# A change to a kernel

A Trainium2 kernel in Tile. Each change is traced through the code before it is run; then its result is given, and at the end why.

## The inputs

From the reference program:

~~~python
D_MODEL = 1024
BATCH = 1
SEQ = 4096
DEPTH = 1
HEAD_DIM = 64
SB_HEADS = 8
SW_HEADS = 8
SW_KV_HEADS = 2
SB_WIDTH = SB_HEADS * HEAD_DIM
SW_WIDTH = SW_HEADS * HEAD_DIM
SW_KV_WIDTH = SW_KV_HEADS * HEAD_DIM
MIX_WIDTH = SB_WIDTH + SW_WIDTH
WINDOW = 128
BLOCK = 128
RMS_EPS = 1e-6
NEG_INF = -1e30
IN_SPLIT_SIZES = (SB_WIDTH, SB_WIDTH, SB_WIDTH, SB_WIDTH, SW_WIDTH, SW_KV_WIDTH, SW_KV_WIDTH, SW_WIDTH)
IN_WIDTH = 4 * SB_WIDTH + 2 * SW_WIDTH + 2 * SW_KV_WIDTH
kernel_name = "hymba_stickbreak_swa_sink_adaln"
_drawn_inputs = setup_inputs
def setup_inputs(seed: int = 0) -> dict:
    key = jax.random.key(seed)
    ks = jax.random.split(key, 11)
    D = D_MODEL
    x = jax.random.normal(ks[0], (BATCH, SEQ, D), jnp.float32)
    c = jax.random.normal(ks[1], (BATCH, D), jnp.float32)
    w_ada = jax.random.normal(ks[2], (DEPTH, D, 3 * D), jnp.float32) * (0.5 * D ** -0.5)
    b_ada = jax.random.normal(ks[3], (DEPTH, 3 * D), jnp.float32) * 0.01
    norm_g = 1.0 + 0.01 * jax.random.normal(ks[4], (DEPTH, D), jnp.float32)
    w_in = jax.random.normal(ks[5], (DEPTH, D, IN_WIDTH), jnp.float32) * (D ** -0.5)
    sinks = jax.random.normal(ks[6], (DEPTH, SW_HEADS), jnp.float32) * 0.5
    w_out = jax.random.normal(ks[7], (DEPTH, MIX_WIDTH, D), jnp.float32) * (MIX_WIDTH ** -0.5)
    final_g = 1.0 + 0.01 * jax.random.normal(ks[8], (D,), jnp.float32)
    return {"x": x, "c": c, "w_ada": w_ada, "b_ada": b_ada, "norm_g": norm_g,
            "w_in": w_in, "sinks": sinks, "w_out": w_out, "final_g": final_g}
def setup_inputs(seed=0):
    import zlib
    import numpy as np
    out = dict(_drawn_inputs(seed))
    spreads = {}
    factors = {'b_ada': 8.0, 'norm_g': 8.0, 'sinks': 200.0, 'final_g': 200.0}
    for name, (base, spread) in spreads.items():
        noise = np.random.default_rng([zlib.crc32(name.encode()), seed]).standard_normal(out[name].shape)
        drawn = base * np.exp(spread * noise) if base else spread * noise
        out[name] = __import__('jax').numpy.asarray(drawn.astype(out[name].dtype))
    for name, factor in factors.items():
        out[name] = (out[name] * factor).astype(out[name].dtype)
    return out
~~~

## The kernel

This version passes the check below.

~~~python
from contextlib import ExitStack
import concourse.bass as bass
import concourse.tile as tile
from concourse import mybir
from concourse._compat import with_exitstack
F32 = mybir.dt.float32
F16 = mybir.dt.float16
BF16 = mybir.dt.bfloat16
I32 = mybir.dt.int32
AF = mybir.ActivationFunctionType
ALU = mybir.AluOpType
PSUM = bass.MemoryType.PSUM
DRAM = bass.MemoryType.DRAM
D = 1024
KD = D // 128
NCH = 26
VCH = (8, 9, 10, 11, 21)
SBQ, SBK, SBV, SBG, SWQ, SWK, SWV, SWG = 0, 4, 8, 12, 16, 20, 21, 22
T = 512
NB = T // 128
EPS = 1e-6
HS = 16.0
WS = 1024.0
PROJ = 1.0 / (HS * WS)
YS = 1.0 / 16.0
OUTS = 1.0 / (YS * WS)
NEG = -1e30
OORD = (4, 5, 6, 7, 0, 1, 2, 3)
TICK = 5200.0
LAG, LAG2, TAIL = 7000.0, 2000.0, 3500.0
PASSES = ((0, 0), (0, 1), (1, 0))
class Ring:
    def __init__(self, pool, n):
        self.pool, self.n, self.at = pool, n, {}
    def tile(self, shape, dtype, tag=None, name=None):
        if tag is None:
            return self.pool.tile(shape, dtype, name=name)
        i = self.at.get(tag, 0)
        self.at[tag] = i + 1
        return self.pool.tile(shape, dtype, tag=f"{tag}{i % self.n}", name=name)
class Kern:
    def __init__(self, tc, x, c, w_ada, b_ada, norm_g, w_in, sinks, w_out, final_g, out):
        self.tc, self.nc = tc, tc.nc
        self.x, self.c, self.w_ada, self.b_ada, self.norm_g = x[0], c, w_ada[0], b_ada, norm_g
        self.w_in, self.sinks, self.w_out, self.final_g, self.out = w_in[0], sinks, w_out[0], final_g, out[0]
        self.S = self.x.shape[0]
        self.NS = self.S // T
        self.general = False
    def open_const(self, ctx):
        tc, nc = self.tc, self.nc
        p = ctx.enter_context(tc.tile_pool(name="const", bufs=1))
        self.const = p
        d = ctx.enter_context(tc.tile_pool(name="dram", bufs=1, space=DRAM))
        self.wsc = {i: d.tile([128, KD, 2, 128], F16, name=f"wsc{i}") for i in range(NCH) if i not in VCH}
        self.ident = p.tile([128, 128], F32, name="ident")
        self.wo = p.tile([128, KD, 2, D], F16, name="wo")
        self.wv = p.tile([128, KD, 2, 640], F16, name="wv")
        self.bias = p.tile([128, 256], BF16, name="bias")
        self.d1 = p.tile([128, 4, 256], BF16, name="d1")
        self.ones = p.tile([128, 1], F32, name="ones")
        self.fg = p.tile([128, D], F32, name="fg")
        self.a16 = p.tile([128, KD], F32, name="a16")
        self.s16 = p.tile([128, KD], F32, name="s16")
        self.sink = p.tile([128, 8], F32, name="sink")
        self.nsink = p.tile([128, 8], F32, name="nsink")
        self.mh = p.tile([128, 1], F32, name="mh")
        self.alive = p.tile([128, 4], F32, name="alive")
    def open_work(self, ctx, sfx, bufs):
        self.P = {}
        for nm, n in bufs.items():
            kw = dict(space=PSUM) if nm in ("mm", "z", "pv") else {}
            self.P[nm] = Ring(ctx.enter_context(self.tc.tile_pool(name=nm + sfx, bufs=1, **kw)), n)
    def f32t(self):
        return self.P["f"].tile([128, D], F32, tag="f", name="f")
    def mm(self):
        return self.P["mm"].tile([128, 512], F32, tag="mm", name="mm")
    def setup_small(self):
        nc = self.nc
        P = self.P
        rows = P["f"].tile([40, 128], F32, tag="f", name="rows")
        nc.sync.dma_start(out=rows[0:8, :], in_=self.c.rearrange("o (k p) -> (o k) p", p=128))
        nc.sync.dma_start(out=rows[8:16, :], in_=self.norm_g.rearrange("o (k p) -> (o k) p", p=128))
        nc.sync.dma_start(out=rows[16:40, :], in_=self.b_ada.rearrange("o (k p) -> (o k) p", p=128))
        nc.gpsimd.memset(self.ident, 0.0)
        nc.gpsimd.affine_select(out=self.ident, in_=self.ident, pattern=[[-1, 128]],
                                compare_op=ALU.not_equal, fill=1.0, base=0, channel_multiplier=1)
        nc.vector.memset(self.mh, -0.5)
        nc.vector.memset(self.ones, 1.0)
        nc.vector.memset(self.alive, 0.0)
        ps = self.mm()
        nc.tensor.transpose(ps[:, 0:40], rows[:, :], self.ident[0:40, 0:40])
        col = self.const.tile([128, 40], F32, name="col")
        nc.vector.tensor_copy(col, ps[:, 0:40])
        cond = self.const.tile([128, KD], F32, name="cond")
        nc.scalar.activation(cond, col[:, 0:8], AF.Sigmoid)
        nc.vector.tensor_tensor(out=cond, in0=cond, in1=col[:, 0:8], op=ALU.mult)
        self.col, self.cond = col, cond
    def mod_part(self, which, k, st):
        nc = self.nc
        acc = self.fg
        ck = self.cond[:, k:k + 1]
        if k == 0:
            nc.vector.tensor_scalar(out=acc, in0=st, scalar1=ck, scalar2=None, op0=ALU.mult)
        else:
            nc.vector.scalar_tensor_tensor(out=acc, in0=st, scalar=ck, in1=acc, op0=ALU.mult, op1=ALU.add)
    def mod_load(self, which, k, st):
        self.nc.sync.dma_start(out=st, in_=self.w_ada[k * 128:(k + 1) * 128, which * D:(which + 1) * D])
    def mod_cols(self, which):
        nc = self.nc
        ps = self.P["pv"].tile([128, 512], F32, tag="pv", name="modps")
        for j in range(KD):
            nc.tensor.matmul(out=ps[:, j:j + 1], lhsT=self.fg[:, j * 128:(j + 1) * 128], rhs=self.ones[:, 0:1],
                             start=True, stop=True)
        mod = self.const.tile([128, KD], F32, name=f"mod{which}")
        o = 16 + which * KD
        nc.vector.tensor_tensor(out=mod, in0=ps[:, 0:KD], in1=self.col[:, o:o + KD], op=ALU.add)
        return mod
    def setup_x0(self):
        nc = self.nc
        stage = self.wo.rearrange("p m e n -> p m (e n)").bitcast(F32)
        xs = [self.x_load(self.x[b * 128:(b + 1) * 128, :]) for b in range(2)]
        for k in range(KD):
            self.mod_load(1, k, stage[:, k])
        xs += [self.x_load(self.x[b * 128:(b + 1) * 128, :]) for b in range(2, NB)]
        xT = self.P["hT"].tile([128, KD, T], F32, tag="hT", name="xT")
        for t in xs[:2]:
            self.x_norm(t)
        self.run_later(9)
        for k in range(KD):
            self.mod_part(1, k, stage[:, k])
            self.mod_load(0, k, stage[:, k])
        for t in xs[2:]:
            self.x_norm(t)
        self.run_later(9)
        scale = self.mod_cols(1)
        nc.vector.tensor_scalar(out=self.a16, in0=scale, scalar1=1.0, scalar2=HS, op0=ALU.add, op1=ALU.mult)
        nc.vector.tensor_tensor(out=self.a16, in0=self.a16, in1=self.col[:, 8:16], op=ALU.mult)
        for k in range(KD):
            ps = self.mm()
            for b in range(NB):
                nc.tensor.transpose(ps[:, b * 128:(b + 1) * 128], xs[b][:, k * 128:(k + 1) * 128], self.ident)
            nc.scalar.activation(xT[:, k, :], ps, AF.Identity, scale=self.a16[:, k:k + 1])
        self.stage_load()
        self.stage_load()
        self.stage_load()
        for k in range(KD):
            self.mod_part(0, k, stage[:, k])
        shift = self.mod_cols(0)
        self.stage_split()
        nc.vector.tensor_scalar(out=self.s16, in0=shift, scalar1=HS, scalar2=None, op0=ALU.mult)
        self.spare = xT
        hT = self.hT[0] = self.P["hT"].tile([128, KD, 2, T], F16, tag="hT", name="hT")
        for k in range(KD):
            nc.scalar.activation(hT[:, k, 0, :], xT[:, k, :], AF.Identity, bias=self.s16[:, k:k + 1])
            nc.vector.scalar_tensor_tensor(out=hT[:, k, 1, :], in0=xT[:, k, :], scalar=self.s16[:, k:k + 1],
                                           in1=hT[:, k, 0, :], op0=ALU.add, op1=ALU.subtract)
    def setup_masks(self):
        nc = self.nc
        nc.sync.dma_start(out=self.sink, in_=self.sinks.to_broadcast([128, 8]))
        nc.vector.tensor_scalar(out=self.nsink, in0=self.sink, scalar1=-1.0, scalar2=None, op0=ALU.mult)
        rel = self.P["y32"].tile([128, 256], F32, tag="y32", name="rel")
        nc.gpsimd.iota(rel, pattern=[[-1, 256]], base=128, channel_multiplier=1,
                       allow_small_or_imprecise_dtypes=True)
        nc.vector.tensor_scalar(out=self.bias, in0=rel, scalar1=-1.0, scalar2=None, op0=ALU.mult)
        nc.gpsimd.affine_select(out=self.bias, in_=self.bias, pattern=[[-1, 256]], compare_op=ALU.is_ge,
                                fill=NEG, base=128, channel_multiplier=1)
        nc.gpsimd.affine_select(out=self.bias, in_=self.bias, pattern=[[1, 256]], compare_op=ALU.is_ge,
                                fill=NEG, base=-1, channel_multiplier=-1)
        nc.gpsimd.memset(self.d1, 1.0)
        nc.gpsimd.affine_select(out=self.d1, in_=self.d1, pattern=[[0, 4], [1, 256]], compare_op=ALU.is_ge,
                                fill=0.0, base=-128, channel_multiplier=-1)
    def setup_wo_items(self):
        nc = self.nc
        st = {}
        def load(i):
            if i >= 2 * KD:
                return
            t = st[i] = self.spare.rearrange("p (a b) t -> p a (b t)", b=2)[:, i % 4, :]
            if i < KD:
                self.mod_load(2, i, t)
            else:
                nc.sync.dma_start(out=t, in_=self.w_out[(i - KD) * 128:(i - KD + 1) * 128, :])
        def gates(i):
            self.mod_part(2, i, st.pop(i))
        def bcast():
            gb = st["gb"] = self.fg
            for k in range(KD):
                sl = gb[:, k * 128:(k + 1) * 128]
                nc.vector.scalar_tensor_tensor(out=sl, in0=self.ident, scalar=self.col[:, 32 + k:33 + k], in1=sl,
                                               op0=ALU.mult, op1=ALU.add)
            ones = self.f32t()[:, 0:128]
            nc.vector.memset(ones, 1.0)
            self.later(5, lambda: spread(ones))
        def spread(ones):
            gb = st["gb"]
            pss = [self.mm(), self.mm()]
            for n in range(2):
                nc.tensor.matmul(out=pss[n], lhsT=ones, rhs=gb[:, n * 512:(n + 1) * 512], start=True, stop=True)
            for n in range(2):
                nc.vector.tensor_scalar(out=gb[:, n * 512:(n + 1) * 512], in0=pss[n], scalar1=WS, scalar2=None,
                                        op0=ALU.mult)
        def wo(i):
            t = st.pop(i)
            m = i - KD
            nc.gpsimd.tensor_tensor(out=t, in0=t, in1=st["gb"], op=ALU.mult)
            nc.scalar.activation(self.wo[:, m, 0, :], t, AF.Copy)
            nc.gpsimd.tensor_tensor(out=self.wo[:, m, 1, :], in0=t, in1=self.wo[:, m, 0, :], op=ALU.subtract)
        def first():
            for i in range(3):
                load(i)
        def step(i):
            load(i + 3)
            gates(i) if i < KD else wo(i)
        out = [(0.0, first)] + [(0.0, lambda i=i: step(i)) for i in range(KD)] + [(0.0, bcast)]
        out += [(0.0, lambda: None)] * 3 + [(0.0, lambda i=i: step(i)) for i in range(KD, 2 * KD)]
        return out + [(0.0, self.load_fg)]
    def stage_load(self):
        if self.spos[0] < len(self.sorder):
            c = self.sorder[self.spos[0]]
            self.spos[0] += 1
            st = self.f32t().rearrange("p (k n) -> p k n", n=128)
            self.nc.sync.dma_start(out=st, in_=self.w_in[:, c * 128:(c + 1) * 128].rearrange("(k p) n -> p k n", p=128))
            self.staged.append(st)
    def stage_split(self):
        nc = self.nc
        if self.spos[1] >= self.spos[0]:
            return
        c = self.sorder[self.spos[1]]
        self.spos[1] += 1
        st = self.staged.pop(0)
        if SBV <= c < SBV + 4:
            dst = self.wv[:, :, :, (c - SBV) * 128:(c - SBV + 1) * 128]
        elif c == SWV:
            dst = self.wv[:, :, :, 512:640]
        else:
            dst = self.wq[(0, c)] = self.P["w"].tile([128, KD, 2, 128], F16, tag="w", name="w")
        nc.scalar.activation(dst[:, :, 0, :], st, AF.Copy, scale=WS)
        nc.vector.scalar_tensor_tensor(out=dst[:, :, 1, :], in0=st, scalar=WS, in1=dst[:, :, 0, :],
                                       op0=ALU.mult, op1=ALU.subtract)
        if c not in VCH:
            nc.sync.dma_start(out=self.wsc[c][:], in_=dst)
    def w_prefetch(self, s, c):
        t = self.wq[(s, c)] = self.P["w"].tile([128, KD, 2, 128], F16, tag="w", name="w")
        self.nc.scalar.dma_start(out=t, in_=self.wsc[c][:])
    def load_fg(self):
        self.nc.sync.dma_start(out=self.fg, in_=self.final_g.unsqueeze(0).to_broadcast([128, D]))
    def rinv(self, ssq):
        nc = self.nc
        r = self.P["sm"].tile([128, 1], F32, tag="r", name="r")
        nc.gpsimd.tensor_scalar(out=r, in0=ssq, scalar1=1.0 / D, scalar2=EPS, op0=ALU.mult, op1=ALU.add)
        nc.gpsimd.tensor_tensor(out=r, in0=r, in1=self.mh, op=ALU.pow)
        return r
    def x_load(self, src):
        xt = self.f32t()
        self.nc.sync.dma_start(out=xt, in_=src)
        return xt
    def ssq(self, xt):
        junk = self.P["h32"].tile([128, D], BF16, tag="h32", name="junk")
        ssq = self.P["sm"].tile([128, 1], F32, tag="ssq", name="ssq")
        self.nc.scalar.activation(junk, xt, AF.Square, accum_out=ssq)
        return self.rinv(ssq)
    def x_norm(self, xt):
        r = self.ssq(xt)
        self.later(2, lambda: self.nc.vector.tensor_scalar(out=xt, in0=xt, scalar1=r, scalar2=None, op0=ALU.mult))
    def later(self, n, fn):
        if self.general:
            fn()
        else:
            self.deferred.append([n, fn])
    def run_later(self, n=1):
        todo = self.deferred
        self.deferred = []
        for d in todo:
            d[0] -= n
            if d[0] <= 0:
                d[1]()
            else:
                self.deferred.append(d)
    def x_items(self, s, row0):
        nc = self.nc
        st = {}
        def load(g):
            for b in (2 * g, 2 * g + 1):
                st[b] = self.x_load(self.x[bass.ds(row0 + b * 128, 128), :])
        def norm(g):
            for b in (2 * g, 2 * g + 1):
                self.x_norm(st[b])
        def tr(g, k):
            if g == 0 and k == 0:
                self.hT[s] = self.P["hT"].tile([128, KD, 2, T], F16, tag="hT", name="hT")
            hT = self.hT[s]
            ps = self.mm()
            for j in range(2):
                for i in range(2):
                    kk = k + j
                    nc.tensor.transpose(ps[:, j * 256 + i * 128: j * 256 + (i + 1) * 128],
                                        st[2 * g + i][:, kk * 128:(kk + 1) * 128], self.ident)
            h = self.P["h32"].tile([128, 2, 256], F32, tag="h32", name="h32")
            for j in range(2):
                kk = k + j
                nc.scalar.activation(h[:, j, :], ps[:, j * 256:(j + 1) * 256], AF.Identity,
                                     bias=self.s16[:, kk:kk + 1], scale=self.a16[:, kk:kk + 1])
            cols = slice(g * 256, (g + 1) * 256)
            nc.vector.tensor_copy(hT[:, k:k + 2, 0, cols], h)
            nc.gpsimd.tensor_tensor(out=hT[:, k:k + 2, 1, cols], in0=h, in1=hT[:, k:k + 2, 0, cols], op=ALU.subtract)
        out = []
        for g in range(2):
            out.append(([(0.0, lambda g=g: load(g))], [(0.0, lambda g=g: norm(g))],
                        [(440.0, lambda g=g, k=k: tr(g, k)) for k in range(0, KD, 2)]))
        return out
    def chunk_items(self, s, c, evac):
        nc = self.nc
        st = {}
        items = []
        def part(k0):
            if k0 == 0:
                st["ps"] = self.mm()
                self.advance_w(s)
            elif k0 == 4 and s == 0 and self.spos[1] < 11:
                self.advance_w(s)
            w, hT, ps = self.wq[(s, c)], self.hT[s], st["ps"]
            for k in range(k0, k0 + 2):
                for i, (a, b) in enumerate(PASSES):
                    nc.tensor.matmul(out=ps, lhsT=w[:, k, a, :], rhs=hT[:, k, b, :],
                                     start=(k == 0 and i == 0), stop=(k == KD - 1 and i == 2))
            if k0 == KD - 2:
                evac(ps)
                del self.wq[(s, c)]
        for k0 in range(0, KD, 2):
            items.append((1300.0, lambda k0=k0: part(k0)))
        return items
    def split_heads(self, ps, dst, scale=(PROJ, PROJ)):
        nc = self.nc
        a, b = scale
        nc.scalar.activation(dst[0:64, 0], ps[0:64], AF.Copy, scale=a)
        nc.scalar.activation(dst[64:128, 1], ps[64:128], AF.Copy, scale=b)
        nc.vector.scalar_tensor_tensor(out=dst[64:128, 0], in0=ps[0:64], scalar=a, in1=dst[0:64, 0],
                                       op0=ALU.mult, op1=ALU.subtract)
        nc.vector.scalar_tensor_tensor(out=dst[0:64, 1], in0=ps[64:128], scalar=b, in1=dst[64:128, 1],
                                       op0=ALU.mult, op1=ALU.subtract)
    def evac_q(self, s, pair):
        def f(ps):
            nc = self.nc
            t = self.P["q"].tile([128, 2, 2, T], F16, tag="q", name="q")
            h = 2 * (pair - 4)
            self.split_heads(ps, t[:, 0], (PROJ, PROJ) if pair < 4 else (PROJ * 2.0 ** (h - 2), PROJ * 2.0 ** (h - 1)))
            nc.sync.dma_start(out=t[0:64, 1], in_=t[64:128, 0])
            nc.sync.dma_start(out=t[64:128, 1], in_=t[0:64, 0])
            self.q[(s, pair)] = t
        return f
    def evac_k(self, s, pair, pool):
        def f(ps):
            t = self.P[pool].tile([128, 2, T], F16, tag=pool, name=pool)
            self.split_heads(ps, t)
            self.k[(s, pair)] = t
        return f
    def evac_g(self, s, pair):
        def f(ps):
            nc = self.nc
            t = self.P["gs"].tile([128, T], F32, tag="gs", name="gs")
            nc.scalar.activation(t, ps, AF.Sigmoid, scale=PROJ)
            nc.vector.scalar_tensor_tensor(out=t, in0=ps, scalar=PROJ * YS / WS, in1=t, op0=ALU.mult, op1=ALU.mult)
            self.g[(s, pair)] = t
        return f
    def v_items(self, s, blk0):
        nc = self.nc
        st = {}
        def evac(ps, tb, cols):
            if tb not in st:
                st[tb] = self.v[blk0 + tb] = self.P["v"].tile([128, 2, 640], F16, tag="v", name="v")
            else:
                self.vready.add(blk0 + tb)
            t = st[tb]
            nc.scalar.activation(t[:, 0, cols], ps, AF.Copy, scale=PROJ)
            nc.vector.scalar_tensor_tensor(out=t[:, 1, cols], in0=ps, scalar=PROJ, in1=t[:, 0, cols],
                                           op0=ALU.mult, op1=ALU.subtract)
        def part(tb, k0):
            if k0 == 0:
                st["ps"] = self.mm()
            hT, ps = self.hT[s], st["ps"]
            for k in range(k0, k0 + 2):
                for i, (b, a) in enumerate(PASSES):
                    nc.tensor.matmul(out=ps, lhsT=hT[:, k, b, tb * 128:(tb + 1) * 128], rhs=self.wv[:, k, a, 0:512],
                                     start=(k == 0 and i == 0), stop=(k == KD - 1 and i == 2))
            if k0 == KD - 2:
                evac(ps, tb, slice(0, 512))
        def shared(tb):
            hT = self.hT[s]
            if tb == 0:
                st["sw"] = self.mm()
            ps = st["sw"][:, tb * 128:(tb + 1) * 128]
            for k in range(KD):
                for i, (b, a) in enumerate(PASSES):
                    nc.tensor.matmul(out=ps, lhsT=hT[:, k, b, tb * 128:(tb + 1) * 128], rhs=self.wv[:, k, a, 512:640],
                                     start=(k == 0 and i == 0), stop=(k == KD - 1 and i == 2))
            if tb == NB - 1:
                for b in range(NB):
                    evac(st["sw"][:, b * 128:(b + 1) * 128], b, slice(512, 640))
        items = []
        for tb in range(NB):
            items.append([(1300.0, lambda tb=tb, k0=k0: part(tb, k0)) for k0 in range(0, KD, 2)])
        items.append([(1350.0, lambda tb=tb: shared(tb)) for tb in range(NB)])
        return items
    def att_s1(self, s, pair, g, st):
        nc = self.nc
        P = self.P
        sw = pair >= 4
        kkey = (s, 4) if sw else (s, pair)
        kt, q = self.k[kkey], self.q[(s, pair)]
        kp = self.kp[4 if sw else pair]
        z = P["z"].tile([128, 4, 256], F32, tag="z", name="z")
        for h in range(2):
            kh = (pair - 4) // 2 if sw else h
            for i in range(2):
                qb = 2 * g + i
                cols = slice(qb * 128, (qb + 1) * 128)
                o = z[:, h * 2 + i, :]
                if qb == 0:
                    for j in range(2):
                        nc.tensor.matmul(out=o[:, 0:128], lhsT=q[:, j, h, cols], rhs=kp[:, kh, :],
                                         start=(j == 0), stop=(j == 1))
                    for j in range(2):
                        nc.tensor.matmul(out=o[:, 128:256], lhsT=q[:, j, h, cols], rhs=kt[:, kh, 0:128],
                                         start=(j == 0), stop=(j == 1))
                else:
                    for j in range(2):
                        nc.tensor.matmul(out=o, lhsT=q[:, j, h, cols], rhs=kt[:, kh, (qb - 1) * 128:(qb + 1) * 128],
                                         start=(j == 0), stop=(j == 1))
        if g == 0 and (not sw or pair == 7):
            nc.sync.dma_start(out=kp, in_=kt[:, :, T - 128:T])
        if not sw:
            nb = P["nb"].tile([128, 4, 256], F32, tag="nb", name="nb")
            be = P["beta"].tile([128, 4, 256], F32, tag="beta", name="beta")
            nc.scalar.activation(nb, z, AF.Sigmoid, scale=-0.125)
            nc.scalar.activation(be, z, AF.Sigmoid, scale=0.125)
            nc.gpsimd.affine_select(out=be[:, :, 128:256], in_=be[:, :, 128:256], pattern=[[0, 4], [-1, 128]],
                                    compare_op=ALU.is_ge, fill=0.0, base=-1, channel_multiplier=1)
            d1 = self.d1.rearrange("p u n -> p (u n)")[:, ::-1]
            nbf = nb.rearrange("p u n -> p (u n)")[:, ::-1]
            nc.vector.tensor_tensor_scan(out=nbf, data0=nbf, data1=d1, initial=1.0, op0=ALU.mult, op1=ALU.max)
            if self.general:
                nc.vector.tensor_copy(self.carry[:, 2 * g:2 * g + 2, 2 * pair:2 * pair + 2].rearrange("p i h -> p h i"),
                                      nb[:, :, 0].rearrange("p (h i) -> p h i", i=2))
            elif s * NB + 2 * g >= 2:
                nc.vector.tensor_tensor(out=self.alive, in0=self.alive, in1=nb[:, :, 0], op=ALU.max)
            nc.vector.tensor_tensor(out=be[:, :, 0:255], in0=be[:, :, 0:255], in1=nb[:, :, 1:256], op=ALU.mult)
            w = be
        else:
            sp = P["nb"].tile([128, 4, 256], F32, tag="nb", name="sp")
            p = P["beta"].tile([128, 4, 256], F32, tag="beta", name="p")
            nm = P["sm"].tile([128, 4], F32, tag="nm", name="nm")
            sm = P["sm"].tile([128, 4], F32, tag="smm", name="smm")
            es = P["sm"].tile([128, 4], F32, tag="es", name="es")
            h0 = (pair - 4) * 2
            first = (s == 0 and g == 0 and not self.general)
            for u in range(4):
                h = h0 + u // 2
                c0 = 128 if (first and u % 2 == 0) else 0
                bias = self.bias0 if (self.general and g == 0 and u % 2 == 0) else self.bias
                nc.vector.tensor_tensor_reduce(out=sp[:, u, c0:256], in0=z[:, u, c0:256], in1=bias[:, c0:256],
                                               scale=-2.0 ** -(h + 1), scalar=self.nsink[:, h:h + 1], op0=ALU.add, op1=ALU.min,
                                               accum_out=nm[:, u:u + 1])
            for u in range(4):
                c0 = 128 if (first and u % 2 == 0) else 0
                if c0:
                    nc.gpsimd.memset(p[:, u, 0:128], 0.0)
                nc.scalar.activation(p[:, u, c0:256], sp[:, u, c0:256], AF.Exp, scale=-1.0, bias=nm[:, u:u + 1],
                                     accum_out=sm[:, u:u + 1])
            sk = self.sink[:, h0:h0 + 2].unsqueeze(2).to_broadcast([128, 2, 2])
            nc.vector.tensor_tensor(out=es.rearrange("p (a b) -> p a b", b=2), in0=nm.rearrange("p (a b) -> p a b", b=2),
                                    in1=sk, op=ALU.add)
            nc.scalar.activation(es, es, AF.Exp)
            nc.vector.tensor_tensor(out=sm, in0=sm, in1=es, op=ALU.add)
            nc.vector.reciprocal(sm, sm)
            for u in range(4):
                nc.gpsimd.tensor_scalar(out=p[:, u, :], in0=p[:, u, :], scalar1=sm[:, u:u + 1], scalar2=1.0,
                                        op0=ALU.mult, op1=ALU.mult)
            w = p
        st["w32"] = w.rearrange("p u n -> p (u n)")
    def split_w(self, st):
        nc = self.nc
        w = st["w32"]
        t = st["w"] = self.P["w16"].tile([128, 2, D], F16, tag="w16", name="w16")
        nc.scalar.activation(t[:, 0], w, AF.Copy, scale=WS)
        nc.vector.scalar_tensor_tensor(out=t[:, 1], in0=w, scalar=WS, in1=t[:, 0], op0=ALU.mult, op1=ALU.subtract)
    def att_s2(self, st):
        wT = st["wT"] = self.P["wT"].tile([128, 2, KD, 128], F16, tag="wT", name="wT")
        for e in range(2):
            self.nc.sync.dma_start_transpose(out=wT[:, e], in_=st["w"][:, e, :])
    def att_s3(self, s, pair, g, st, blk0):
        nc = self.nc
        sw = pair >= 4
        wT = st["wT"].rearrange("p e (h c) n -> p e h (c n)", h=2)
        pv = self.P["pv"].tile([128, 256], F32, tag="pv", name="pv")
        b = blk0 + 2 * g
        for n, (vb, c0, c1, o0) in enumerate(((b, 128, 384, 0), (b - 1, 0, 128, 0), (b + 1, 384, 512, 128))):
            v = self.v[vb]
            for i, (a, e) in enumerate(PASSES):
                for h in range(2):
                    vc = 512 + (pair - 4) // 2 * 64 if sw else pair * 128 + h * 64
                    nc.tensor.matmul(out=pv[h * 64:(h + 1) * 64, o0:o0 + c1 - c0], lhsT=v[:, a, vc:vc + 64],
                                     rhs=wT[:, e, h, c0:c1], start=(n == 0 and i == 0), stop=(n == 2 and i == 2),
                                     skip_group_check=True)
        cols = slice(g * 256, (g + 1) * 256)
        if self.general and not sw:
            nc.vector.tensor_copy(self.acc[:, pair, cols], pv)
            return
        self.gate(s, pair, g, pv)
    def gate(self, s, pair, g, pv):
        nc = self.nc
        if g == 0:
            self.yT[(s, pair)] = self.P["yT"].tile([128, 2, T], F16, tag="yT", name="yT")
        y = self.yT[(s, pair)]
        cols = slice(g * 256, (g + 1) * 256)
        y32 = self.P["y32"].tile([128, 256], F32, tag="y32", name="y32")
        nc.vector.tensor_tensor(out=y32, in0=pv, in1=self.g[(s, pair)][:, cols], op=ALU.mult)
        nc.vector.tensor_copy(y[:, 0, cols], y32)
        nc.gpsimd.tensor_tensor(out=y[:, 1, cols], in0=y32, in1=y[:, 0, cols], op=ALU.subtract)
    def o_items(self, s, tb, row0):
        nc = self.nc
        st = {}
        items = []
        rows = bass.ds(row0 + tb * 128, 128)
        def norm(xt):
            r = self.ssq(xt)
            self.later(2, lambda: store(xt, r))
        def store(xt, r):
            nc.vector.scalar_tensor_tensor(out=xt, in0=xt, scalar=r, in1=self.fg, op0=ALU.mult, op1=ALU.mult)
            nc.sync.dma_start(out=self.out[rows, :], in_=xt)
        def part(n, ms):
            if n == 0 and ms[0] == OORD[0]:
                st["x"] = self.f32t()
                nc.sync.dma_start(out=st["x"], in_=self.x[rows, :])
            if ms[0] == OORD[0]:
                st[n] = self.mm()
            ps = st[n]
            for m in ms:
                y = self.yT[(s, m)]
                for i, (a, b) in enumerate(PASSES):
                    nc.tensor.matmul(out=ps, lhsT=y[:, a, tb * 128:(tb + 1) * 128],
                                     rhs=self.wo[:, m, b, n * 512:(n + 1) * 512],
                                     start=(m == OORD[0] and i == 0), stop=(m == OORD[-1] and i == 2))
            if ms[-1] == OORD[-1]:
                xt = st["x"]
                sl = slice(n * 512, (n + 1) * 512)
                nc.vector.scalar_tensor_tensor(out=xt[:, sl], in0=ps, scalar=OUTS, in1=xt[:, sl],
                                               op0=ALU.mult, op1=ALU.add)
                if n == 1:
                    self.later(1, lambda: norm(xt))
        items = []
        for n in range(2):
            groups = [OORD[0:2], OORD[2:4], OORD[4:6], OORD[6:7], OORD[7:8]]
            items.append([(650.0 * len(ms), lambda n=n, ms=ms: part(n, ms)) for ms in groups])
        return items
    def o_block(self, s, tb, row0):
        return [it for half in self.o_items(s, tb, row0) for it in half]
    def advance_w(self, s):
        if s == 0 and self.spos[1] < len(self.sorder):
            self.stage_load()
            self.stage_split()
        elif s != "G" and self.wpos < len(self.worder):
            self.w_prefetch(*self.worder[self.wpos])
            self.wpos += 1
    def main(self):
        nc = self.nc
        NS = self.NS
        self.hT, self.q, self.k, self.g, self.v, self.yT, self.wq = {}, {}, {}, {}, {}, {}, {}
        self.kp = [self.P["kp"].tile([128, 2, 128], F16, name=f"kp{i}") for i in range(5)]
        order = [SWK] + [SWG + p for p in range(4)] + [SWQ + p for p in range(4)]
        for p in range(4):
            order += [SBK + p, SBQ + p, SBG + p]
        self.worder = [(s, c) for s in range(1, NS) for c in order]
        self.sorder = [SWK, SWG, SWG + 1, SWG + 2, SBV, SWG + 3, SBV + 1, SWQ, SBV + 2, SBV + 3, SWV] + order[6:]
        self.spos, self.staged = [0, 0], []
        self.wpos = 0
        self.vready, self.deferred = {-1}, []
        self.setup_small()
        self.setup_masks()
        for i in range(5):
            nc.gpsimd.memset(self.kp[i], 0.0)
        v0 = self.P["v"].tile([128, 2, 640], F16, tag="v", name="v")
        nc.gpsimd.memset(v0, 0.0)
        self.v[-1] = v0
        self.setup_x0()
        self.stage_load()
        self.stage_split()
        fill = []
        ticks = []
        self.groups = []
        extra = []
        def add(items, after=-1):
            for ns, f in items:
                fill.append((ns, f, after))
                if extra and len(fill) % 3 == 0:
                    fill.append((0.0, extra.pop(0)[1], -1))
        def pair_groups(s, pair):
            for g in range(2):
                self.groups.append((len(fill), s, pair, g))
        last_group = {}
        for s in range(NS):
            add(self.chunk_items(s, SWK, self.evac_k(s, 4, "ksw")))
            for p in range(4):
                add(self.chunk_items(s, SWG + p, self.evac_g(s, 4 + p)))
            vi = self.v_items(s, s * NB)
            add(self.chunk_items(s, SWQ, self.evac_q(s, 4)))
            pair_groups(s, 4)
            nv = 5 if s else 3
            vo = [0, 1, 4, 2, 3]
            for i in vo[:nv]:
                add(vi[i])
            if s == 0:
                extra += self.setup_wo_items()
            for p in range(1, 4):
                add(self.chunk_items(s, SWQ + p, self.evac_q(s, 4 + p)))
                pair_groups(s, 4 + p)
                if s > 0:
                    add(self.o_block(s - 1, p - 1, (s - 1) * T), last_group[s - 1])
                elif p < 3:
                    add(vi[vo[2 + p]])
            if s > 0:
                add(self.o_block(s - 1, 3, (s - 1) * T), last_group[s - 1])
            xi = self.x_items(s + 1, (s + 1) * T) if s + 1 < NS else []
            for p in range(4):
                chunks = [self.chunk_items(s, SBK + p, self.evac_k(s, p, "ksb")),
                          self.chunk_items(s, SBQ + p, self.evac_q(s, p)),
                          self.chunk_items(s, SBG + p, self.evac_g(s, p))]
                for j, ch in enumerate(chunks):
                    for it in ch:
                        add([it])
                    pg = p - (1 if s == 0 else 0)
                    if xi and pg in (0, 1) and j == 2:
                        add(xi[pg][0])
                    if xi and pg in (1, 2) and j == 0:
                        add(xi[pg - 1][1])
                pair_groups(s, p)
                if xi and pg in (1, 2):
                    add(xi[pg - 1][2])
            assert not extra
            last_group[s] = len(self.groups) - 1
        for t0 in range(0, NB, 2):
            halves = [h for tb in (t0, t0 + 1) for h in self.o_items(NS - 1, tb, (NS - 1) * T)]
            for h in halves:
                add(h[:-1], len(self.groups) - 3)
            for h in halves:
                add(h[-1:], len(self.groups) - 2 + t0 // 2)
        G = self.groups
        state = [dict() for _ in G]
        nt = 2 * len(G) + 4
        done_s3 = [-1]
        def run_tick(t):
            g = t // 2
            if t % 2 == 1:
                if g < len(G):
                    self.split_w(state[g])
                    self.later(2, lambda: self.att_s2(state[g]))
                return
            if g >= 2:
                _, s, p, gg = G[g - 2]
                self.att_s3(s, p, gg, state[g - 2], s * NB)
                state[g - 2] = None
                done_s3[0] = g - 2
            if g < len(G):
                _, s, p, gg = G[g]
                self.att_s1(s, p, gg, state[g])
        def ready(t, i):
            g = t // 2
            ok = True
            if t % 2 == 0:
                ok = g >= len(G) or G[g][0] <= i
                if g >= 2:
                    _, s, p, gg = G[g - 2]
                    ok = ok and (s * NB + 2 * gg + 1) in self.vready
            return ok
        start = [0.0]
        for ns, _, _ in fill:
            start.append(start[-1] + ns)
        pr = [start[G[2 * n][0]] + (LAG if G[2 * n][2] >= 4 else LAG2) for n in range(len(G) // 2)]
        pr.append(pr[-1] + 4 * TAIL)
        due = [pr[j // 4] + (j % 4) * min(TICK, (pr[j // 4 + 1] - pr[j // 4]) / 4.0) for j in range(2 * len(G))]
        due += [pr[-1] + TAIL * j for j in range(nt - len(due))]
        t = 0
        for i, (ns, f, after) in enumerate(fill):
            while done_s3[0] < after or (t < nt and due[t] <= start[i] and ready(t, i)):
                if done_s3[0] < after:
                    self.run_later(9)
                run_tick(t)
                t += 1
            if ns:
                self.run_later()
            f()
        while t < nt:
            self.run_later(9)
            run_tick(t)
            t += 1
        while self.deferred:
            self.run_later(9)
    def reach_flag(self):
        nc = self.nc
        m = self.P["sm"].tile([128, 1], F32, tag="ssq", name="am")
        nc.vector.tensor_reduce(out=m, in_=self.alive, op=ALU.max, axis=mybir.AxisListType.X)
        ps = self.mm()
        nc.tensor.transpose(ps[0:1, 0:128], m, self.ident)
        nc.vector.tensor_reduce(out=m[0:1], in_=ps[0:1, 0:128], op=ALU.max, axis=mybir.AxisListType.X)
        self.flag = self.const.tile([1, 1], I32, name="flag")
        nc.vector.tensor_scalar(out=self.flag, in0=m[0:1], scalar1=0.0, scalar2=None, op0=ALU.is_gt)
    def older(self, qb, idx):
        nc = self.nc
        P = self.P
        kt = P["kv"].tile([128, 8, 128], F16, tag="ko", name="ko")
        vt = P["kv"].tile([128, 2, 512], F16, tag="vo", name="vo")
        nc.sync.dma_start(out=kt, in_=self.kd[bass.ds(idx, 1)].rearrange("o p h n -> (o p) h n"))
        nc.sync.dma_start(out=vt, in_=self.vd[bass.ds(idx, 1)].rearrange("o p j n -> (o p) j n"))
        z = P["z"].tile([128, 8, 128], F32, tag="z", name="zo")
        for h in range(8):
            for j in range(2):
                nc.tensor.matmul(out=z[:, h, :], lhsT=self.q[("G", h // 2)][:, j, h % 2, qb * 128:(qb + 1) * 128],
                                 rhs=kt[:, h, :], start=(j == 0), stop=(j == 1))
        st = {"w": P["w16"].tile([128, 2, D], F16, tag="w16", name="w16o")}
        for e in range(2):
            nb = P["nb"].tile([128, 4, 129], F32, tag="nb", name="nbo")
            be = P["beta"].tile([128, 4, 128], F32, tag="beta", name="beo")
            d1 = P["d1"].tile([128, 4, 129], F32, tag="d1", name="d1o")
            zz = z[:, 4 * e:4 * e + 4, :]
            cr = self.carry[:, qb, 4 * e:4 * e + 4]
            nc.vector.memset(d1, 0.0)
            nc.vector.tensor_copy(d1[:, :, 128], cr)
            nc.vector.memset(nb, 0.0)
            nc.scalar.activation(nb[:, :, 0:128], zz, AF.Sigmoid, scale=-0.125)
            nc.scalar.activation(be, zz, AF.Sigmoid, scale=0.125)
            nbf = nb.rearrange("p u n -> p (u n)")[:, ::-1]
            d1f = d1.rearrange("p u n -> p (u n)")[:, ::-1]
            nc.vector.tensor_tensor_scan(out=nbf, data0=nbf, data1=d1f, initial=1.0, op0=ALU.mult, op1=ALU.max)
            nc.vector.tensor_copy(cr, nb[:, :, 0])
            nc.vector.tensor_tensor(out=be, in0=be, in1=nb[:, :, 1:129], op=ALU.mult)
            w, t = be.rearrange("p u n -> p (u n)"), st["w"][:, :, 512 * e:512 * e + 512]
            nc.scalar.activation(t[:, 0], w, AF.Copy, scale=WS)
            nc.vector.scalar_tensor_tensor(out=t[:, 1], in0=w, scalar=WS, in1=t[:, 0], op0=ALU.mult, op1=ALU.subtract)
        self.att_s2(st)
        wT = st["wT"]
        pv = P["pv"].tile([128, 4, 128], F32, tag="pv", name="pvo")
        for p in range(4):
            for i, (a, b) in enumerate(PASSES):
                for h in range(2):
                    c = (2 * p + h) * 64
                    nc.tensor.matmul(out=pv[h * 64:(h + 1) * 64, p, :], lhsT=vt[:, a, c:c + 64],
                                     rhs=wT[:, b, 2 * p + h, :], start=(i == 0), stop=(i == 2), skip_group_check=True)
        acc = self.acc[:, :, qb * 128:(qb + 1) * 128]
        nc.vector.tensor_tensor(out=acc, in0=pv, in1=acc, op=ALU.add)
    def run_general(self, ctx):
        tc, nc = self.tc, self.nc
        NS = self.NS
        self.general = True
        self.open_work(ctx, "g", dict(f=3, hT=1, w=2, q=4, ksb=1, ksw=1, kp=1, v=4, nb=1, beta=1, w16=1, wT=1, gs=5,
                                      h32=1, y32=1, yT=8, sm=4, d1=1, kv=1, gp=1, mm=4, z=1, pv=2))
        dp = ctx.enter_context(tc.tile_pool(name="dramg", bufs=1, space=DRAM))
        nblk = NS * NB + 3
        self.kd = dp.tile([nblk, 128, 8, 128], F16, name="kd")
        self.vd = dp.tile([nblk, 128, 2, 512], F16, name="vd")
        gp = self.P["gp"]
        self.acc = gp.tile([128, 4, T], F32, name="acc")
        self.carry = gp.tile([128, NB, 8], F32, name="carry")
        self.bias0 = gp.tile([128, 256], BF16, name="bias0")
        vprev = gp.tile([128, 2, 640], F16, name="vprev")
        self.kp = [self.P["kp"].tile([128, 2, 128], F16, name=f"kpg{i}") for i in range(5)]
        for t in self.kp + [vprev]:
            nc.vector.memset(t, 0.0)
        nc.vector.tensor_copy(self.bias0, self.bias)
        nc.vector.memset(self.bias0[:, 0:128], NEG)
        zero = self.P["f"].tile([128, 1024], F16, tag="f", name="zero")
        nc.vector.memset(zero, 0.0)
        for i in range(3):
            nc.sync.dma_start(out=self.kd[i], in_=zero.rearrange("p (h n) -> p h n", n=128))
            nc.sync.dma_start(out=self.vd[i], in_=zero.rearrange("p (j n) -> p j n", n=512))
        def run(items):
            for _, f in items:
                f()
        with tc.For_i(0, NS, 1) as s:
            self.hT, self.q, self.k, self.g, self.v, self.yT, self.wq = {}, {}, {}, {}, {}, {}, {}
            row0 = s * T
            def chunk(c, evac):
                self.w_prefetch("G", c)
                run(self.chunk_items("G", c, evac))
            def attend(pair):
                for g in range(2):
                    st = {}
                    self.att_s1("G", pair, g, st)
                    self.split_w(st)
                    self.att_s2(st)
                    self.att_s3("G", pair, g, st, 0)
            for g in self.x_items("G", row0):
                for it in g:
                    run(it)
            self.v[-1] = vprev
            for it in self.v_items("G", 0):
                run(it)
            for tb in range(NB):
                nc.sync.dma_start(out=self.vd[bass.ds(s * NB + (tb + 3), 1)].rearrange("o p j n -> (o p) j n"),
                                  in_=self.v[tb][:, :, 0:512])
            chunk(SWK, self.evac_k("G", 4, "ksw"))
            for p in range(4):
                chunk(SWQ + p, self.evac_q("G", 4 + p))
                chunk(SWG + p, self.evac_g("G", 4 + p))
                attend(4 + p)
            for p in range(4):
                chunk(SBK + p, self.evac_k("G", p, "ksb"))
                kt = self.k[("G", p)]
                for tb in range(NB):
                    nc.sync.dma_start(
                        out=self.kd[bass.ds(s * NB + (tb + 3), 1), :, 2 * p:2 * p + 2, :].rearrange(
                            "o p h n -> (o p) h n"),
                        in_=kt[:, :, tb * 128:(tb + 1) * 128])
                chunk(SBQ + p, self.evac_q("G", p))
                chunk(SBG + p, self.evac_g("G", p))
                attend(p)
            with tc.For_i(0, s * NB + 2, 1) as jj:
                for qb in range(NB):
                    idx = nc.s_assert_within(s * NB - jj + (qb + 1), 0, NS * NB + 2,
                                             skip_runtime_bounds_check_because="jj is at most s * NB + 1")
                    self.older(qb, idx)
            for p in range(4):
                for g in range(2):
                    self.gate("G", p, g, self.acc[:, p, g * 256:(g + 1) * 256])
            for tb in range(NB):
                run(self.o_block("G", tb, row0))
            nc.vector.tensor_copy(vprev, self.v[NB - 1])
            nc.vector.tensor_copy(self.bias0, self.bias)
BUFS = dict(f=4, hT=2, w=3, q=2, ksb=2, ksw=1, kp=1, v=5, nb=1, beta=1, w16=1, wT=2, gs=5, h32=2, y32=1, yT=12, sm=2,
            mm=4, z=1, pv=2)
def finish(tc, kn):
    reach = tc.nc.values_load(kn.flag[0:1, 0:1], min_val=0, max_val=1)
    with tc.If(reach > 0):
        with ExitStack() as gctx:
            kn.run_general(gctx)
@with_exitstack
def body(ctx, tc, x, c, w_ada, b_ada, norm_g, w_in, sinks, w_out, final_g, out):
    kn = Kern(tc, x, c, w_ada, b_ada, norm_g, w_in, sinks, w_out, final_g, out)
    kn.open_const(ctx)
    with ExitStack() as wctx:
        kn.open_work(wctx, "", BUFS)
        with tc.manual_schedule():
            kn.main()
            kn.reach_flag()
    finish(tc, kn)
_INS = ["x", "c", "w_ada", "b_ada", "norm_g", "w_in", "sinks", "w_out", "final_g"]
def kernel(**inputs):
    import numpy as _np
    import concourse.bacc as _bacc
    from concourse.bass_utils import run_bass_kernel_spmd as _run
    nc = _bacc.Bacc("TRN2", target_bir_lowering=False, num_devices=1)
    arrays, args = {}, []
    for name in _INS:
        a = _np.ascontiguousarray(inputs[name])
        arrays[f"in_{name}_dram"] = a
        args.append(nc.dram_tensor(f"in_{name}_dram", a.shape, mybir.dt.from_np(a.dtype), kind="ExternalInput").ap())
    args.append(nc.dram_tensor("out_0_dram", tuple(inputs["x"].shape), F32, kind="ExternalOutput").ap())
    with tile.TileContext(nc) as tc:
        body(tc, *args)
    r = _run(nc, [arrays], core_ids=[0])
    return r.results[0]["out_0_dram"]
~~~

## The check

Each version is built for the chip and then run in the instruction-level simulator with its race detector on. The run must end, and the outputs must be finite and agree with the reference within bounds. A version can fail by a data race, a semaphore race, a deadlock, NaN or inf, wrong values, a read of memory that it has not written, or a refusal by the build. The simulator fills memory that was never written with NaN and refuses most reads of bytes that still belong to an earlier tile. Tile gives a tile its slot at its first write; tiles of one tag take their slots in the order in which the code first writes them, while other ready work may be reordered; a deadlock over slots is found when the kernel is built.

## Change 1, to the kernel above

~~~diff
--- before.py
+++ after.py
@@ -662,6 +662,8 @@
             if g < len(G):
                 _, s, p, gg = G[g]
                 self.att_s1(s, p, gg, state[g])
+                if g == len(G) - 1:
+                    self.later(8, self.reach_flag)
         def ready(t, i):
             g = t // 2
             ok = True
@@ -839,7 +841,6 @@
         kn.open_work(wctx, "", BUFS)
         with tc.manual_schedule():
             kn.main()
-            kn.reach_flag()
     finish(tc, kn)
 _INS = ["x", "c", "w_ada", "b_ada", "norm_g", "w_in", "sinks", "w_out", "final_g"]
 def kernel(**inputs):
~~~

### Trace

1. Hunks.
 - Hunk 1, in `run_tick`: after `self.att_s1(...)`, when `g == len(G) - 1`, `self.later(8, self.reach_flag)` is queued. It touches `alive`, the `sm` ring tag `ssq`, one tile of the PSUM ring `mm` (4 slots, tags mm0..mm3), `const` tile `flag`, and the deferred list.
 - Hunk 2, in `body`: `kn.reach_flag()` after `kn.main()` is removed. The `mm` and `ssq` allocations move inside `main`.

2. Is the flag made at all, and before its read? `while self.deferred: self.run_later(9)` ends `main`, so the callback must run before `finish` does `values_load(kn.flag...)`. `self.general` is False, so `later` queues it rather than calling it. `reach_flag` takes no argument and `d[1]()` passes none. The `const` pool is opened on the outer `ctx`, so `flag` outlives `wctx`. This closes.

3. Does the reduction miss a write of `alive`? S = 4096, T = 512, NS = 8, with 16 groups per s, so len(G) = 128. Group 127 is s=7, pair 3, g=1. Its `att_s1` issues the last `op=ALU.max` into `self.alive`, and the queueing line follows it. All 128 calls precede the callback, and Tile tracks `reduce <- alive` as a read after write. The value is complete.

4. When does it fire? Tick 254 has g = 127. `ready` needs `G[127][0] <= i`, where G[127][0] is the fill length after the last chunk, called i0. The first closing item sits at i0 with `after = len(self.groups) - 3` = 125. Tick 254 runs `att_s3` of group 125 and sets `done_s3` to 125, so the loop at i0 runs ticks through 254 and stops. The `run_later(9)` there comes before `run_tick(254)` and does not count the new entry. Tick 255 is due at start[i0] + 2000 + 3*3500 = +12500, so it is not due.
 Countdown, one per item by `if ns: self.run_later()`: item 0 gives 7, item 1 gives 6, item 2 gives 5, item 3 gives 4, item 4 gives 3, item 5 gives 2, item 6 gives 1, item 7 gives 0. No `run_later(9)` intervenes, since items 0..15 all have after = 125. `reach_flag` is therefore emitted just before item 7.

5. What is open then? For t0 = 0, `halves` holds A (tb0,n0), B (tb0,n1), C (tb1,n0), D (tb1,n1), each of 5 items. `add(h[:-1])` puts 4 items of each: A = 0..3, B = 4..7, C = 8..11, D = 12..15. The finishing items `h[-1:]` are 16..19. `st[n] = self.mm()` is taken at each half's first item, so all four accumulators stay live until item 16. Four `mm` slots exist.

6. Slots by hand, with A's ring index k (mod 4).
 Before the change: A=k, B=k+1, C=k+2, D=k+3. All four fit, and the old `reach_flag` took its tile after every evacuation.
 After it: A=k, B=k+1, flag transpose=k+2, C=k+3, D=k+4, which is A's tag. Each such tag has `bufs=1`.
 Can the flag's own tile be got? Slot k+2 holds an older finished tile, so its transpose goes ahead and its reader on VectorE follows at once. That part closes.
 Can D start? D's first matmul (item 12) needs A released. A's release depends on all its accessors: the `OORD[7:8]` matmuls of item 16 and the `scalar_tensor_tensor` evacuation after them. Those matmuls are written after item 12 on the same TensorE queue, and the Trainium skill's TensorE page says matmuls start and complete in program order. D waits for A and A's last matmul stands behind D: a cycle.

7. Could item 16 be scheduled ahead of item 12? Item 16 needs `yT(7,3)` from tick 256 and not D, so a free reordering would dissolve the cycle. The code is built under `with tc.manual_schedule():`, and the hand-placed ticks are meaningful only if written order is kept. The body of `manual_schedule` is left out, which leaves a small doubt.

8. Remaining places. Tag `ssq` has 2 slots. `ssq` tiles are consumed by `rinv` in the call that makes them, and `m` is used up within `reach_flag`, so no tile there is held across it. `ps[0:1, 0:128]` is 128 fp32 in one bank, and the transpose operands are the same as before. For t0 = 2 the four halves again take four tiles in a row, which is sound by itself.

9. Forecast: the one fault is the fifth `mm` tile placed between A and D, giving a slot wait on TensorE that nothing earlier can satisfy. The slot cycle is found when the kernel is built, before any value is computed. Data, flag timing and operand legality all closed.

Verdict before the run: it deadlocks (chance of passing: 7 in 100).

### Result

The version deadlocked.

~~~text
DeadlockException: Deadlock detected!
Tile mm_17308 (needed by I-17309, InstMatmult from kernel.py::540) is waiting for a slot of tag 'mm3' of pool 'mm' (bufs=1); all of that tag's slots are held by mm_17227.
If the tiles on a line above must be live at the same time, raise bufs= for their tag or give some of them another tag.
  line 857, in kernel: with tile.TileContext(nc) as tc:
~~~

## Trying a fix

Step 6 found it, and the message settles step 7's doubt: mm_17308, first written by InstMatmult I-17309, is D. It needs tag mm3, bufs=1, which mm_17227, half A, holds. The flag's `self.mm()` shifted D onto A's tag, so the repair must take that tile outside `mm`.

~~~diff
--- before.py
+++ after.py
@@ -701,5 +701,5 @@
         m = self.P["sm"].tile([128, 1], F32, tag="ssq", name="am")
         nc.vector.tensor_reduce(out=m, in_=self.alive, op=ALU.max, axis=mybir.AxisListType.X)
-        ps = self.mm()
+        ps = self.P["pv"].tile([128, 512], F32, tag="pv", name="flagps")
         nc.tensor.transpose(ps[0:1, 0:128], m, self.ident)
         nc.vector.tensor_reduce(out=m[0:1], in_=ps[0:1, 0:128], op=ALU.max, axis=mybir.AxisListType.X)
~~~

Halves A to D again take four consecutive `mm` tags. The flag takes a `pv` slot last held by group 124, whose `gate` read is written long before. Groups 126 and 127 then take the slots of group 125 and the flag, both with readers already written. Each `pv` tile is read out in the call that makes it, and `modps` already has this shape, so PSUM does not grow. A second fault hidden by the build stop is the small remaining risk. Chance of passing: 92 in 100.

The patched version passed the check.

The run confirms that the build orders every instruction and that the values hold in the simulator; the patched version was not run on a chip. The patch cures the fault for the check and keeps the flag's early place. It gives up only that the flag now takes its turn in the two-slot `pv` ring, between the tiles of groups 125 and 126. No other printed place needs the mend. The "must" before the patch was too strong. A count of 1 in `self.later` would write the flag's `mm` tile just before A, so A to D would again take four consecutive tags. That variant was not run.

## Why change 1 failed

The deciding rule comes from the code and the message: each ring tag has `bufs=1`, and with `mm=4` and `i % self.n` a fifth ring tile cannot fall among four that stay live. Before the change `kn.reach_flag()` ran after `kn.main()`, when every half had been evacuated, so its tile never stood between A and D.

On a chip. The build stops while the instructions are being ordered, so no program exists and nothing reaches a chip.

The trace in hindsight. The forecast was right. Steps 4 to 6 decided it, and they hold. The recount agrees: 16 groups per s give 128; item 7 starts at +8450, before the +12500 of tick 255.

Step 7 rested on the left-out body of `manual_schedule`; the result settles that doubt, since A's last matmul was not moved ahead of D. The trace named no second fault, and the patched version showed none.

To carry over. When a deferred helper that takes a tile from a rotating ring is moved into a stretch that keeps all slots of that ring live, work out the item at which it fires and recount the tags. One short-lived extra tile can shift the last long-lived one onto the first one's slot.
